# A change to a kernel

A Trainium2 kernel in raw Bass. Each change is traced through the code before it is run; then its result is given, and at the end why.

## The inputs

From the reference program:

~~~python
D_MODEL = 1024
BATCH = 1
SEQ = 512
DEPTH = 2
CHUNK = 64
Q_BLOCK = 128
N_MIXERS = 2
N_MLA_LAYERS = (DEPTH + 1) // 2
N_GDN_LAYERS = DEPTH // 2
MLA_HEADS = D_MODEL // 128
MLA_NOPE = 128
MLA_ROPE = 64
MLA_V = 128
MLA_Q_LORA = 3 * D_MODEL // 8
MLA_KV_LORA = D_MODEL // 4
ROPE_THETA = 10000.0
GDN_HEADS = D_MODEL // 128
GDN_DK = 128
GDN_DV = 128
GDN_CONV = 4
D_FF = 4 * D_MODEL
NORM_EPS = 1e-6
MAX_POS_OFFSET = 65536
kernel_name = 'hybrid_mla_gdn_sandwich_adaln'
~~~

The reference program's inputs, by name, type and shape:

~~~text
x: float32 [1, 512, 1024]
c: float32 [1, 1024]
positions: int32 [1, 512]
ada_w: float32 [2, 1024, 6144]
ada_b: float32 [2, 6144]
sandwich_g: float32 [2, 4, 1024]
mla_w_in: float32 [1, 1024, 704]
mla_q_norm_g: float32 [1, 384]
mla_kv_norm_g: float32 [1, 256]
mla_w_uq: float32 [1, 384, 1536]
mla_w_ukv: float32 [1, 256, 2048]
mla_w_o: float32 [1, 1024, 1024]
gdn_w_in: float32 [1, 1024, 4112]
gdn_conv_w: float32 [1, 4, 3072]
gdn_a_log: float32 [1, 8]
gdn_dt_bias: float32 [1, 8]
gdn_out_norm_g: float32 [1, 128]
gdn_w_o: float32 [1, 1024, 1024]
ffn_w1: float32 [2, 1024, 4096]
ffn_w2: float32 [2, 4096, 1024]
~~~

## The kernel

This version passes the check below. Parts that the changes do not touch are left out, as marked.

~~~python
from contextlib import ExitStack
import numpy as np
import concourse.bass as bass
from concourse import mybir
F32 = mybir.dt.float32
F32R = mybir.dt.float32r
I32 = mybir.dt.int32
ALU = mybir.AluOpType
ACT = mybir.ActivationFunctionType
AX = mybir.AxisListType
P = 128
D = 1024
SEQ = 512
KD = D // P
# ... lines 15 to 21 stand in the diff
NOPE = 128
KQ = Q_LORA // P
# ... lines 24 to 28 left out
QKV_W = 3 * D
ATT_SCALE = float((NOPE + ROPE) ** -0.5)
MASKED = -1e30
# ... lines 32 to 34 left out
V_CONV = V_SW + 64
N_VEC = V_CONV + 96
C_ID, C_TRI, C_MASK = 0, P, 2 * P
C_FREQ = C_MASK + LEVELS * P // 2
C_SIGN, C_EARLY, C_LATE = C_FREQ + 1, C_FREQ + 2, C_FREQ + 2 + P
N_CONST = C_LATE + P
def constants():
    out = np.zeros((P, N_CONST), np.float32)
    j, c = np.arange(P)[:, None], np.arange(P)[None, :]
# ... lines 44 to 50 stand in the diff
    freq = ROPE_THETA ** (-np.arange(half) / half)
    out[:, C_FREQ] = freq[np.arange(P) % half]
    out[:, C_SIGN] = np.where(np.arange(P) % ROPE < half, -1.0, 1.0)
# ... lines 54 to 61 left out
def build(nc, a, out):
# ... lines 63 to 67 left out
    with root:
        sems = {}
        def sem(name):
            if name not in sems:
                sems[name] = root.enter_context(nc.semaphore(name))
            return sems[name]
        def sb(stack, name, shape, dt=F32, side="left"):
            return stack.enter_context(nc.sbuf_tensor(name, shape, dt, side=side))
        bank = [root.enter_context(nc.psum_tensor(f"bank{i}", [P, 512], F32)) for i in range(8)]
# ... lines 77 to 82 left out
        const = sb(root, "const", [P, N_CONST])
# ... lines 84 to 89 left out
        ident = const[:, C_ID:C_ID + P]
        w_loaded = [sem("w_loaded0"), sem("w_loaded1")]
        w_hi_ready, w_lo_ready, tile_done = sem("w_hi_ready"), sem("w_lo_ready"), sem("tile_done")
        def load_weights(sp, n, src, g=0):
            if n >= 2:
                sp.wait_ge(w_lo_ready, n - 1 + 8 * g)
            at = 0
            for part in src if isinstance(src, list) else [src]:
                k, cols = part.shape[1:]
                dst = w_raw[n % 2][:, 0:size[n]].rearrange("p (k n) -> p k n", k=k)[:, :, at:at + cols]
# ... lines 100 to 106 left out
        def rest_weights(dve, n, g=0):
            dve.wait_ge(w_hi_ready, n + 1 + 8 * g)
            dve.tensor_tensor(w_lo[n % 2][:, 0:size[n]], w_raw[n % 2][:, 0:size[n]],
                              w_hi[n % 2][:, 0:size[n]].bitcast(F32), ALU.subtract).then_inc(w_lo_ready, 1)
# ... lines 111 to 119 left out
        def src_of(n):
            if n == N_UQ - 1:
                w, at = rows(a["mla_w_in"][0], KD), 256 * n
# ... lines 123 to 125 left out
            if n < N_UKV:
                w, at = rows(a["mla_w_uq"][0], KQ), 2 * (NOPE + ROPE) * (n - N_UQ)
# ... lines 128 to 135 left out
            if n < N_GWO:
                kind = (n - N_GDN) // 4
                at = 256 * ((n - N_GDN) % 4) + (D, 0, 2 * D, QKV_W + 2 * HEADS)[kind]
# ... lines 139 to 160 left out
        def load_ada(sp, m, g=0):
# ... lines 162 to 356 left out
        rope_t = [sb(low_stack, f"rope_t{i}", [P, SEQ], side="right") for i in range(2)]
# ... lines 358 to 515 left out
                def step(ins, n):
                    ins.then_inc(angle_step, 1)
                    dve.wait_ge(angle_step, n)
# ... lines 519 to 582 left out
        with nc.Block() as block:
# ... lines 584 to 631 left out
            def _(act):
                for n in range(N_UQ, N_WO):
                    round_weights(act, n + 1)
                    for i in range(2 if n < N_UKV else 8):
# ... lines 636 to 640 left out
                        else:
                            dst = v_tok[:, i - 4, 512 * (n - N_UKV):512 * (n - N_UKV + 1)]
# ... lines 643 to 660 left out
        with ExitStack() as st, nc.Block() as block:
# ... lines 662 to 665 left out
            inv_ready, prob_ready, turned, turned_copied = sem("inv_ready"), sem("prob_ready"), sem("turned"), sem("turned_copied")
# ... lines 667 to 763 left out
        def out_projection_parts(name, n0, s_hi, s_lo, ada_at, edge, s_ready=None):
# ... lines 765 to 833 left out
        def mlp(name, l, n0, f_hi, f_lo, with_ada):
# ... lines 835 to 838 left out
            relu = [sb(u_stack, f"{name}_relu{i}", [P, SEQ], side="right") for i in range(2)]
            usq = [sb(u_stack, f"{name}_usq{i}", [P, SEQ], side="right") for i in range(2)]
# ... lines 841 to 851 left out
            with nc.Block() as block:
# ... lines 853 to 927 left out
                def _(dve):
# ... lines 929 to 931 left out
                    def body(g, final):
                        for j in range(8):
# ... lines 934 to 947 left out
                            else:
                                for i in range(2):
# ... lines 950 to 952 left out
                                    dve.tensor_tensor(y[:, t - 8], y[:, t - 8], bank[4 + t % 2][:],
                                                      ALU.add).then_inc(y_added, 1)
# ... lines 955 to 958 left out
                            if not final or (j < 7 and n0 + 24 + j + 2 < N_END):
                                rest_weights(dve, n0 + j + 2, g)
                    groups(dve, body)
# ... lines 962 to 970 stand in the diff
            return v.unsqueeze(1).to_broadcast([P, TT, P])
        def over_cols(v):
            return v.unsqueeze(2).to_broadcast([P, TT, P])
        def halves(v, l, which):
            m = 1 << l
            return v.rearrange("p (b two m) -> p b two m", two=2, m=m)[:, :, which, :]
        def packed(v, l):
            return v.rearrange("p (b m) -> p b m", m=1 << l)
        def gdn(h_hi, h_lo):
            st = ExitStack()
            kt, ke, lt, inv_t, inv = (sb(st, v, [P, HEADS, SEQ]) for v in ("kt", "ke", "lt", "inv_t", "inv"))
            work = sb(st, "work", [P, 4, SEQ])
            state = sb(st, "state", [P, HEADS, P])
            v_conv = sb(st, "v_conv", [P, 2, SEQ])
            (g_, beta, g_cum, e_g, e_end, to_end, key_sq, key_ln, key_inv, g_key, kb_scale, ke_scale, q_eps, o_rms) = (
# ... lines 986 to 997 stand in the diff
            head_in = inv[:, 6, 320:336].rearrange("p (i h) -> p i h", h=HEADS)
            ba_f = inv[0:2 * HEADS, 7, :]
# ... lines 1000 to 1018 stand in the diff
                sem("scan_" + v) for v in ("o", "up", "state", "o_squared", "o_kept", "o_summed", "oz"))
            on_mean, on_root, on_inv, on_rows, on_scaled, on_hi, on_rest = (
                sem("on_" + v) for v in ("mean", "root", "inv", "rows", "scaled", "hi", "rest"))
# ... lines 1022 to 1028 left out
            def conv_dst(T):
                return kt[:, T] if T < FIRST_Q else q[:, T - FIRST_Q] if T < FIRST_V else v_conv[:, T % 2]
            def conv_tap(T, j):
                at = V_CONV + 24 * j + 8 * (1, 0, 2)[T // 8] + T % 8
# ... lines 1033 to 1038 stand in the diff
                    sp.dma_start(w_ba, rows(a["gdn_w_in"][0], KD)[:, :, QKV_W:QKV_W + 2 * HEADS]).then_inc(gate_in, 16)
                    for i, name in enumerate(("gdn_a_log", "gdn_dt_bias")):
                        sp.dma_start(head_in[:, i], a[name].to_broadcast([P, HEADS])).then_inc(gate_in, 16)
                    for n in (n0, n0 + 1):
                        load_weights(sp, n + 2, src_of(n + 2))
# ... lines 1044 to 1061 stand in the diff
                    sp.dma_start(x[:].rearrange("p k t -> p (k t)"), x_kept).then_inc(x_back, 16)
                    op_sp(sp, 1)
                @block.tensor
                def _(pe):
                    def project(T, k):
                        if k == 0:
                            pe.wait_ge(w_lo_ready, n0 + T // 2 + 1)
                            if T - 2 >= FIRST_Z:
                                pe.wait_ge(z_done, T - 2 - FIRST_Z + 1)
# ... lines 1071 to 1078 left out
                    def sum_of(T):
                        pe.wait_ge(head_squared, T + 1)
                        if T == GROUP or T == FIRST_Q:
                            pe.wait_ge(norm_dve, 1 if T == GROUP else 5)
                        for t in range(TT):
                            at = 32 * (T // 8) + HEADS * t + T % 8
# ... lines 1085 to 1087 left out
                    def turn_k(h):
                        pe.wait_ge(conv_silu, h + 1)
                        pe.wait_ge(norm_dve, 4 if h < GROUP else 8)
                        pe.wait_ge(gate_step, 14)
                        pe.wait_ge(gate_act, 3)
                        if h:
                            pe.wait_ge(k_used, 2 * h)
                        for t in range(TT):
                            pe.transpose(row_bank[:, P * t:P * t + P], kb_scale[:, t, h:h + 1].to_broadcast([P, P]), ident)
                        for t in range(TT):
                            last = pe.transpose(k_bank[:, P * t:P * t + P], kt[:, h, P * t:P * t + P], ident)
# ... lines 1099 to 1118 stand in the diff
                            pe.wait_ge(v_scaled, h)
                        else:
                            pe.wait_ge(k_used, 2 * HEADS)
# ... lines 1122 to 1164 stand in the diff
                        if t == 1 and g == 0:
                            pe.wait_ge(v_scaled, HEADS)
# ... lines 1167 to 1172 left out
                    def new_values(t, g):
# ... lines 1174 to 1183 stand in the diff
                            r = work[:, g, P * i:P * i + P] if t else vb[:, h, 0:P]
                            last = pe.matmul(vn_bank[:, P * i:P * i + P], inv_t[:, h, P * t:P * t + P], r, start=True,
                                             stop=True)
                        last.then_inc(vn_ready, 1)
                    def outputs(t, g):
                        pe.wait_ge(vn_copied, 2 * t + g + 1)
# ... lines 1190 to 1196 stand in the diff
                            vn = work[:, 2 + g, P * i:P * i + P]
# ... lines 1198 to 1209 left out
                    def sum_outputs(t, g):
# ... lines 1211 to 1213 left out
                        for i, h in enumerate(heads_of(g)):
                            at = HEADS * t + h
# ... lines 1216 to 1228 left out
                    for T in range(2, SCAN_AT):
                        if 0 <= T - 3 < FIRST_V:
                            sum_of(T - 3)
                        if T == 6:
# ... lines 1233 to 1269 stand in the diff
                                last = pe.transpose(bank[2][:, 16 * t:16 * t + 16], ba_f[:, P * t:P * t + P],
                                                    ident[0:2 * HEADS, 0:2 * HEADS])
                            last.then_inc(gate_pe, 1)
                    def fill(s0, s1):
                        for s in range(s0, s1):
# ... lines 1275 to 1281 stand in the diff
                        if t:
# ... lines 1283 to 1310 left out
                    op_pe(pe)
# ... lines 1312 to 1340 stand in the diff
                        part = slice(0, P * (TT - 1))
                        pool.tensor_tensor(vb[:, h, part], vb[:, h, part], z[:, h, part], ALU.mult).then_inc(oz_ready, 1)
                    op_pool(pool)
                @block.scalar
                def _(act):
# ... lines 1346 to 1352 stand in the diff
                        act.wait_ge(conv_step, 3 * T + 3)
                        act.activation(conv_dst(T), conv_dst(T), ACT.Silu).then_inc(conv_silu, 1)
                    def square(T):
                        act.wait_ge(conv_silu, T + 1)
# ... lines 1357 to 1359 left out
                    def key_norm(g):
                        act.wait_ge(norm_dve, 4 * g + 1)
                        act.activation(group_of(key_ln, g), group_of(key_sq, g), ACT.Ln).then_inc(norm_act, 1)
                        act.wait_ge(norm_act, 2 * g + 1)
# ... lines 1364 to 1378 stand in the diff
                        act.activation(w_ba_hi[:], w_ba, ACT.Copy).then_inc(gate_act, 1)
# ... lines 1380 to 1450 left out
                def _(dve):
                    def step(ins, n):
                        ins.then_inc(gate_step, 1)
                        dve.wait_ge(gate_step, n)
# ... lines 1455 to 1457 left out
                    def convolve(T):
                        dve.wait_ge(conv_first, T + 1)
                        dst, ps = conv_dst(T), bank[T % 2]
                        for j in range(1, CONV):
                            if j > 1:
                                dve.wait_ge(conv_step, 3 * T + j - 1)
                            dve.scalar_tensor_tensor(dst[:, j:], ps[:, 0:SEQ - j], conv_tap(T, CONV - 1 - j), dst[:, j:],
                                                     ALU.mult, ALU.add).then_inc(conv_step, 1)
# ... lines 1466 to 1469 left out
                    def key_scales(g):
                        dve.wait_ge(norm_act, 2 * g + 2)
                        dve.wait_ge(gate_act, 9)
                        dve.scalar_tensor_tensor(group_of(g_key, g), group_of(key_ln, g), 0.5, group_of(g_cum, g),
                                                 ALU.mult, ALU.add).then_inc(norm_dve, 1)
# ... lines 1475 to 1478 left out
                    def scale_keys(h):
# ... lines 1480 to 1482 left out
                        dve.tensor_tensor(kb[:, h], kt[:, h], row_bank[:], ALU.mult).then_inc(k_used, 1)
                        dve.tensor_tensor(tiles4(ke[:, h]), tiles4(k_bank[:]), over_cols(ke_scale[:, :, h]),
                                          ALU.mult).then_inc(k_used, 1)
# ... lines 1486 to 1529 stand in the diff
                            step(dve.tensor_tensor(t_, ba[:, :, HEADS:], bias, ALU.add), 2)
                            step(dve.scalar_tensor_tensor(abs_, t_, -1.0, t_, ALU.mult, ALU.max), 3)
                            step(dve.tensor_scalar(t_, t_, 0.0, None, ALU.max), 4)
                        if T == 5:
                            dve.wait_ge(gate_pe, 3)
# ... lines 1535 to 1559 stand in the diff
                            step(dve.scalar_tensor_tensor(e_, u_, -1.0, e_, ALU.add, ALU.subtract), 6)
# ... lines 1561 to 1576 left out
                        if T == 18:
                            dve.wait_ge(head_summed, FIRST_V)
# ... lines 1579 to 1590 stand in the diff
                        last.then_inc(r_ready, 1)
                    def next_state(t, g):
                        dve.wait_ge(up_ready, 2 * t + g + 1)
                        if t == 0:
                            dve.tensor_copy(state[:, GROUP * g:GROUP * g + GROUP], tiles4(up_bank_[:])).then_inc(state_ready, 1)
# ... lines 1596 to 1610 left out
                    for g in range(2):
                        dve.wait_ge(o_squared, 6 + g + 1)
                        dve.wait_ge(z_done, HEADS)
                        part = (slice(None), slice(GROUP * g, GROUP * g + GROUP), slice(P * (TT - 1), SEQ))
# ... lines 1615 to 1635 left out
        def h_pair(name):
            st = ExitStack()
# ... lines 1638 to 1701 left out
~~~

## The check

Each version is built for the chip and then run in the instruction-level simulator with its race detector on. The run must end, and the outputs must be finite and agree with the reference within bounds. A version can fail by a data race, a semaphore race, a deadlock, NaN or inf, wrong values, a read of memory that it has not written, or a refusal by the build. The simulator fills memory that was never written with NaN and refuses most reads of bytes that still belong to an earlier tile.

## Change 1, to the kernel above

~~~diff
--- before.py
+++ after.py
@@ -15,7 +15,7 @@
 TT = SEQ // P
 HEADS = 8
 CHUNK = 64
-LEVELS = 7
+LEVELS = 3
 Q_LORA = 384
 KV_LORA = 256
 ROPE = 64
@@ -44,7 +44,7 @@
     out[:, C_ID:C_ID + P] = j == c
     out[:, C_TRI:C_TRI + P] = j <= c
     for l in range(LEVELS):
-        m = 1 << l
+        m = 16 << l
         block = np.arange(P // 2)[None, :] // m
         out[:, C_MASK + l * P // 2:C_MASK + (l + 1) * P // 2] = (j // (2 * m) == block) & (j // m % 2 == 1)
     half = ROPE // 2
@@ -962,9 +962,11 @@
             u_stack.close()
         N_TILES = 24
         FIRST_Q, FIRST_V, FIRST_Z = 8, 16, 24
-        UNITS = HEADS // 2
         GROUP = HEADS // 2
-        K_AT, GRAM_AT, V_AT, INV_AT, SCAN_AT = 8, 11, 19, 19, 26
+        K_AT, GRAM_AT, QUERY_AT, V_AT, SCAN_AT = 8, 9, 11, 19, 26
+        GATHER_AT, BLOCK_AT, LEVEL_AT = (12, 16), (14, 18), (18, 22)
+        BLOCK, PITCH = 16, 17 * 16
+        PARKED = (0, 1, 4, 5)
         def tiles4(v):
             return v.rearrange("p (t c) -> p t c", t=TT)
         def over_tiles(v):
@@ -986,12 +988,17 @@
                 sb(st, v, [P, TT, HEADS]) for v in (
                     "g_", "beta", "g_cum", "e_g", "e_end", "to_end", "key_sq", "key_ln", "key_inv", "g_key", "kb_scale",
                     "ke_scale", "q_eps", "o_rms"))
+            y16 = sb(st, "y16", [P, PITCH])
+            small = state[:].rearrange("p h c -> p (h c)")
+            u16, tmp16, t16 = small[:, 0:PITCH], small[:, PITCH:PITCH + 512], small[:, PITCH + 512:PITCH + 576]
             w_ba_hi = sb(st, "w_ba_hi", [P, KD, 2 * HEADS], F32R)
             w_ba_lo = sb(st, "w_ba_lo", [P, KD, 2 * HEADS], F32R)
             kb, q, aq, vb, z = x, y, kt, lt, inv
             o_hi, o_lo = h_hi, h_lo
             x_kept = nc.dram_tensor("x_kept", (P, KD * SEQ), F32, kind="Internal").ap()
             v_kept = nc.dram_tensor("v_kept", (HEADS, P, SEQ), F32, kind="Internal").ap()
+            u_kept = nc.dram_tensor("u_kept", (2, 8, 4 * TT, BLOCK * BLOCK), F32, kind="Internal").ap()
+            y_kept = nc.dram_tensor("y_kept", (2, 2, 8, 4 * TT, BLOCK * BLOCK), F32, kind="Internal").ap()
             hf, xr = [lt[:, i] for i in range(2)], [lt[:, 2 + i] for i in range(2)]
             t_, abs_, e_, u_, ln_ = (inv[:, 6, 32 * i:32 * i + 32].rearrange("p (t h) -> p t h", h=HEADS) for i in range(5))
             ba = inv[:, 6, 256:320].rearrange("p (t h) -> p t h", h=2 * HEADS)
@@ -1000,19 +1007,22 @@
             w_ba = inv[:, 5, 0:KD * 2 * HEADS].rearrange("p (k n) -> p k n", n=2 * HEADS)
             k_bank, row_bank, norm_bank = bank[2], bank[3], bank[7]
             grow_bank, kk_bank, qk_bank = bank[4], bank[5], bank[6]
-            w_bank, step_bank, step_t_bank = bank[4], bank[5], bank[6]
+            w_bank, step_bank, step_t_bank = bank[4], bank[5], bank[3]
             ks_bank, vn_bank, up_bank_, o_bank = bank[2], bank[3], bank[4], (bank[5], bank[6])
             gate_in, gate_step, gate_act, gate_pe = sem("gate_in"), sem("gate_step"), sem("gate_act"), sem("gate_pe")
             conv_first, conv_step, conv_silu = sem("conv_first"), sem("conv_step"), sem("conv_silu")
             head_squared, head_summed = sem("head_squared"), sem("head_summed")
             norm_dve, norm_act = sem("norm_dve"), sem("norm_act")
             k_turned, k_used = sem("k_turned"), sem("k_used")
-            gram, diff, gram_exp, masked, q_decayed, gram_out = (
-                sem("gram_" + v) for v in ("ready", "diff", "exp", "masked", "q_decayed", "out"))
+            gram, diff, gram_exp, masked, q_decayed, lt_ready, qk_ready, aq_ready = (
+                sem("gram_" + v) for v in ("ready", "diff", "exp", "masked", "q_decayed", "lt", "qk", "aq"))
+            blocks_out, blocks_in, back_out, y_init, block_step, block_done = (
+                sem("block_" + v) for v in ("out", "in", "back_out", "init", "step", "done"))
+            blocks_back = [sem(f"block_back{i}") for i in range(2)]
             v_turned_, v_scaled, x_out = (sem("v_" + v) for v in ("tok", "scaled", "x_out"))
             v_out, v_back = ([sem(f"v_{v}{i}") for i in range(2)] for v in ("out", "back"))
-            inv_set, work_zero, w_ready, w_masked, step_ready, stepped = (
-                sem("inv_" + v) for v in ("set", "zero", "w_ready", "w_masked", "step_ready", "stepped"))
+            inv_zero, work_zero, w_ready, w_masked, step_ready, stepped = (
+                sem("inv_" + v) for v in ("zeroed", "work_zero", "w_ready", "w_masked", "step_ready", "stepped"))
             z_done, ks_ready, r_ready, vn_ready, vn_copied = (
                 sem("scan_" + v) for v in ("z_done", "ks", "r", "vn", "vn_copied"))
             o_ready, up_ready, state_ready, o_squared, o_kept, o_summed, oz_ready = (
@@ -1033,6 +1043,13 @@
                 return vec[:, at:at + 1]
             def heads_of(g):
                 return range(GROUP * g, GROUP * g + GROUP)
+            def diagonal(v, g, b):
+                return v[BLOCK * b:BLOCK * b + BLOCK, GROUP * g:GROUP * g + GROUP, :].rearrange(
+                    "p h (t c) -> p (h t) c", c=P)[:, :, BLOCK * b:BLOCK * b + BLOCK]
+            def square_of(v, m, i, j):
+                v = v.rearrange("p (b s) -> p b s", s=2 * m * (BLOCK + 1))
+                at = BLOCK * i + j
+                return v[:, :, at:at + BLOCK * m].rearrange("p b (i w) -> p b i w", w=BLOCK)[:, :, :, 0:m]
             with nc.Block() as block:
                 @block.sync
                 def _(sp):
@@ -1044,18 +1061,41 @@
                     sp.wait_ge(x_new, 2 * KD)
                     sp.dma_start(x_kept, x[:].rearrange("p k t -> p (k t)")).then_inc(x_out, 16)
                     for T in range(1, 2 * 16 - 2):
+                        if T in GATHER_AT:
+                            g = GATHER_AT.index(T)
+                            sp.wait_ge(lt_ready, GROUP * g + GROUP)
+                            for b in range(8):
+                                sp.dma_start(u_kept[g, b].rearrange("n (j i) -> j n i", i=BLOCK), diagonal(lt, g, b)).then_inc(
+                                    blocks_out, 16)
+                            sp.wait_ge(blocks_out, 16 * 8 * (g + 1))
+                            if g:
+                                sp.wait_ge(block_done, 2)
+                            sp.dma_start(u16[:, 0:BLOCK * BLOCK], u_kept[g].rearrange("b n s -> (b n) s")).then_inc(blocks_in, 16)
+                        if T in BLOCK_AT:
+                            g = BLOCK_AT.index(T)
+                            for i, v in enumerate((y16, u16)):
+                                sp.wait_ge(block_done, 2 * g + i + 1)
+                                sp.dma_start(y_kept[g, i].rearrange("b n s -> (b n) s"), v[:, 0:BLOCK * BLOCK]).then_inc(
+                                    back_out, 16)
+                            sp.wait_ge(back_out, 32 * (g + 1))
+                            sp.wait_ge(inv_zero, 2 * (g + 1))
+                            for b in range(8):
+                                for i, v in enumerate((inv_t, inv)):
+                                    sp.dma_start(diagonal(v, g, b), y_kept[g, i, b].rearrange("n (j i) -> j n i", i=BLOCK)).then_inc(
+                                        blocks_back[g], 16)
                         h = T + 1 - V_AT
-                        if 0 <= h < HEADS - 1:
+                        if h in PARKED:
                             sp.wait_ge(v_scaled, h + 1)
                             sp.dma_start(v_kept[h], v_conv[:, h % 2]).then_inc(v_out[h % 2], 16)
                         if T % 2 and n0 + (T + 3) // 2 < N_GWO:
                             n = n0 + (T + 3) // 2
                             load_weights(sp, n + 2, src_of(n + 2))
-                        if T == 25:
-                            for h in range(HEADS - 1):
-                                sp.wait_ge(w_ready, UNITS * 6 + h // 2 + 1)
-                                sp.wait_ge(v_out[h % 2], 16 * (h // 2 + 1))
-                                sp.dma_start(vb[:, h], v_kept[h]).then_inc(v_back[h // GROUP], 16)
+                        if T in (LEVEL_AT[0] + 3, LEVEL_AT[1] + 3):
+                            g = (T - LEVEL_AT[0]) // 4
+                            for i in range(2):
+                                sp.wait_ge(w_ready, 6 * g + 5)
+                                sp.wait_ge(v_out[i], 16 * (g + 1))
+                                sp.dma_start(vb[:, GROUP * g + i], v_kept[GROUP * g + i]).then_inc(v_back[g], 16)
                     load_weights(sp, N_GWO + 2, src_of(N_GWO + 2))
                     sp.wait_ge(x_out, 16)
                     sp.wait_ge(ks_ready, 6)
@@ -1099,20 +1139,24 @@
                         last.then_inc(k_turned, 1)
                     def gram_of(h):
                         pe.wait_ge(k_used, 2 * h + 1)
-                        pe.wait_ge(conv_silu, FIRST_Q + h + 1)
                         if h:
-                            pe.wait_ge(gram_exp, 2 * h)
-                            pe.wait_ge(gram_out, 2 * h)
+                            pe.wait_ge(gram_exp, 2 * h - 1)
+                            pe.wait_ge(lt_ready, h)
                         for t in range(TT):
                             last = pe.transpose(grow_bank[:, P * t:P * t + P], g_cum[:, t, h:h + 1].to_broadcast([P, P]), ident)
                         last.then_inc(gram, 1)
                         for t in range(TT):
                             tok = slice(P * t, P * t + P)
-                            pe.matmul(kk_bank[:, tok], kt[:, h, tok], kb[:, h, tok], start=True, stop=True)
+                            last = pe.matmul(kk_bank[:, tok], kt[:, h, tok], kb[:, h, tok], start=True, stop=True)
+                        last.then_inc(gram, 1)
+                    def query_of(h):
+                        pe.wait_ge(conv_silu, FIRST_Q + h + 1)
+                        if h:
+                            pe.wait_ge(aq_ready, h)
                         for t in range(TT):
                             tok = slice(P * t, P * t + P)
                             last = pe.matmul(qk_bank[:, tok], kt[:, h, tok], q[:, h, tok], start=True, stop=True)
-                        last.then_inc(gram, 1)
+                        last.then_inc(qk_ready, 1)
                     def turn_v(h):
                         pe.wait_ge(conv_silu, FIRST_V + h + 1)
                         if h:
@@ -1122,43 +1166,44 @@
                         for t in range(TT):
                             last = pe.transpose(k_bank[:, P * t:P * t + P], v_conv[:, h % 2, P * t:P * t + P], ident)
                         last.then_inc(v_turned_, 1)
-                    def off_blocks(l, u):
-                        at = UNITS * l + u
+                    def off_blocks(s, u):
+                        g, l, at = s // 3, 4 + s % 3, 2 * s + u
                         if at:
                             pe.wait_ge(w_masked, at)
                         else:
                             pe.wait_ge(gram_exp, 2 * HEADS)
-                            pe.wait_ge(inv_set, 2 * HEADS)
-                        if l:
-                            pe.wait_ge(stepped, at - UNITS + 1)
+                        if s % 3:
+                            pe.wait_ge(stepped, at - 1)
                         else:
-                            pe.wait_ge(gram_out, 2 * (2 * u + 2))
+                            pe.wait_ge(blocks_back[g], 16 * 16)
                         for i in range(2):
+                            h = GROUP * g + 2 * u + i
                             for t in range(TT):
                                 half = P // 2 * (TT * i + t)
                                 tok = slice(P * t, P * t + P)
-                                last = pe.matmul(packed(w_bank[:, half:half + P // 2], l), lt[:, 2 * u + i, tok],
-                                                 halves(inv[:, 2 * u + i, tok], l, 0), start=True, stop=True)
+                                last = pe.matmul(packed(w_bank[:, half:half + P // 2], l), lt[:, h, tok],
+                                                 halves(inv[:, h, tok], l, 0), start=True, stop=True)
                         last.then_inc(w_ready, 1)
-                    def step_blocks(l, u):
-                        at = UNITS * l + u
+                    def step_blocks(s, u):
+                        g, l, at = s // 3, 4 + s % 3, 2 * s + u
                         pe.wait_ge(w_masked, at + 1)
-                        if u < 2:
-                            pe.wait_ge(work_zero, 2 * l + u + 1)
+                        pe.wait_ge(work_zero, at + 1)
                         if at:
                             pe.wait_ge(stepped, at)
                         else:
-                            pe.wait_ge(gram_out, 2 * HEADS)
+                            pe.wait_ge(lt_ready, HEADS)
+                            pe.wait_ge(k_used, 2 * HEADS)
                         for i in range(2):
+                            h = GROUP * g + 2 * u + i
                             for t in range(TT):
                                 half = P // 2 * (TT * i + t)
                                 tok = slice(P * t, P * t + P)
-                                w = work[:, 2 * (u % 2) + i, tok]
+                                w = work[:, 2 * u + i, tok]
                                 if l < 6:
-                                    pe.matmul(packed(step_bank[:, half:half + P // 2], l), inv_t[:, 2 * u + i, tok],
+                                    pe.matmul(packed(step_bank[:, half:half + P // 2], l), inv_t[:, h, tok],
                                               halves(w, l, 0), start=True, stop=True)
                                 last = pe.matmul(packed(step_t_bank[:, half:half + P // 2], l), w,
-                                                 halves(inv_t[:, 2 * u + i, tok], l, 1), start=True, stop=True)
+                                                 halves(inv_t[:, h, tok], l, 1), start=True, stop=True)
                         last.then_inc(step_ready, 1)
                     def state_keys(t, g):
                         pe.wait_ge(state_ready, 2 * (t - 1) + g + 1)
@@ -1174,10 +1219,9 @@
                         if t:
                             pe.wait_ge(r_ready, 2 * (t - 1) + g + 1)
                         else:
-                            pe.wait_ge(stepped, UNITS * 6 + 2 * g + 2)
-                            pe.wait_ge(v_back[g], 16 * (4 if g == 0 else 3))
-                            if g:
-                                pe.wait_ge(v_scaled, HEADS)
+                            pe.wait_ge(stepped, 12)
+                            pe.wait_ge(v_back[g], 32)
+                            pe.wait_ge(v_scaled, HEADS)
                         if 2 * t + g:
                             pe.wait_ge(vn_copied, 2 * t + g)
                         for i, h in enumerate(heads_of(g)):
@@ -1190,7 +1234,7 @@
                         if t:
                             pe.wait_ge(o_kept, 2 * (t - 1) + g + 1)
                         else:
-                            pe.wait_ge(stepped, UNITS * 7)
+                            pe.wait_ge(aq_ready, HEADS)
                             pe.wait_ge(q_decayed, HEADS)
                         tok = slice(P * t, P * t + P)
                         for i, h in enumerate(heads_of(g)):
@@ -1233,37 +1277,34 @@
                             pe.wait_ge(gate_step, 12)
                             pe.matmul(bank[3][:, 0:32], const[:, C_TRI:C_TRI + P], flat32(g_[:]), start=True, stop=True)
                             pe.matmul(bank[3][:, 32:64], ones[:], flat32(g_[:]), start=True, stop=True).then_inc(gate_pe, 1)
-                        l = T - INV_AT
+                        at = -1
+                        for g in range(2):
+                            if LEVEL_AT[g] <= T < LEVEL_AT[g] + 3:
+                                at = 3 * g + T - LEVEL_AT[g]
                         project(T, 0)
                         if 0 <= T - V_AT:
                             turn_v(T - V_AT)
-                        if l >= 0:
-                            off_blocks(l, 0)
+                        if at >= 0:
+                            off_blocks(at, 0)
                         project(T, 1)
                         if 0 <= T - K_AT < HEADS:
                             turn_k(T - K_AT)
-                        if l > 0:
-                            step_blocks(l - 1, 3)
                         project(T, 2)
-                        if l >= 0:
-                            off_blocks(l, 1)
+                        if at >= 0:
+                            off_blocks(at, 1)
                         project(T, 3)
                         if 0 <= T - GRAM_AT < HEADS:
                             gram_of(T - GRAM_AT)
-                        if l >= 0:
-                            step_blocks(l, 0)
+                        if at >= 0:
+                            step_blocks(at, 0)
                         project(T, 4)
-                        if l >= 0:
-                            off_blocks(l, 2)
                         project(T, 5)
-                        if l >= 0:
-                            step_blocks(l, 1)
+                        if 0 <= T - QUERY_AT < HEADS:
+                            query_of(T - QUERY_AT)
+                        if at >= 0:
+                            step_blocks(at, 1)
                         project(T, 6)
-                        if l >= 0:
-                            off_blocks(l, 3)
                         project(T, 7)
-                        if l >= 0:
-                            step_blocks(l, 2)
                         if T == 2:
                             pe.wait_ge(gate_act, 2)
                             for t in range(TT):
@@ -1275,7 +1316,6 @@
                             project(SCAN_AT + s // KD, s % KD)
                     fill(0, 1)
                     turn_v(HEADS - 1)
-                    step_blocks(6, 3)
                     fill(1, 3)
                     for t in range(TT):
                         s = 12 * t
@@ -1312,29 +1352,44 @@
                 @block.gpsimd
                 def _(pool):
                     edge_pool(pool, 1, hf)
-                    for h in range(HEADS):
-                        pool.tensor_copy(tiles4(inv_t[:, h]), over_tiles(ident)).then_inc(inv_set, 1)
+                    def first_y():
+                        pool.memset(y16[:], 0.0).then_inc(y_init, 1)
+                        pool.wait_ge(y_init, 3 if filled else 1)
+                        pool.memset(y16[:, 0:PITCH:BLOCK + 1], 1.0).then_inc(y_init, 1)
+                    filled = False
+                    first_y()
                     pool.wait_ge(gate_step, 15)
                     pool.wait_ge(gate_act, 9)
-                    for h in range(HEADS):
-                        pool.tensor_copy(tiles4(inv[:, h]), over_tiles(ident)).then_inc(inv_set, 1)
-                    for h in range(HEADS):
-                        d = tiles4(work[:, h % 2])
-                        pool.wait_ge(diff, h + 1)
-                        pool.affine_select(d, d, pattern=[[0, TT], [1, P]], compare_op=ALU.is_ge, fill=MASKED, base=0,
-                                           channel_multiplier=-1).then_inc(masked, 1)
-                        pool.wait_ge(gram_exp, 2 * h + 1)
-                        pool.wait_ge(gram, 2 * h + 2)
-                        pool.tensor_tensor(q[:, h], q[:, h], work[:, 2 + h % 2], ALU.mult).then_inc(q_decayed, 1)
-                    pool.wait_ge(gram_out, 2 * HEADS)
-                    pool.wait_ge(q_decayed, HEADS)
-                    for b in range(2):
-                        pool.memset(work[:, 2 * b:2 * b + 2], 0.0).then_inc(work_zero, 1)
-                    for l in range(1, 7):
-                        for b in range(2):
-                            pool.wait_ge(step_ready, UNITS * (l - 1) + 2 + b + 1)
-                            w = halves(work[:, 2 * b:2 * b + 2].rearrange("p i c -> p (i c)"), l, 1)
-                            pool.memset(w, 0.0).then_inc(work_zero, 1)
+                    for T in range(GRAM_AT, 26):
+                        h = T - GRAM_AT
+                        if h < HEADS:
+                            d = tiles4(inv[:, h])
+                            pool.wait_ge(diff, h + 1)
+                            pool.affine_select(d, d, pattern=[[0, TT], [1, P]], compare_op=ALU.is_ge, fill=MASKED, base=0,
+                                               channel_multiplier=-1).then_inc(masked, 1)
+                        h = T - QUERY_AT
+                        if 0 <= h < HEADS:
+                            pool.wait_ge(gram_exp, 2 * h + 1)
+                            pool.wait_ge(qk_ready, h + 1)
+                            pool.tensor_tensor(q[:, h], q[:, h], inv_t[:, h], ALU.mult).then_inc(q_decayed, 1)
+                        if T in (BLOCK_AT[0] + 1, BLOCK_AT[1] + 1):
+                            g = (T - BLOCK_AT[0]) // (BLOCK_AT[1] - BLOCK_AT[0])
+                            pool.wait_ge(q_decayed, GROUP * (g + 1))
+                            pool.memset(inv_t[:, GROUP * g:GROUP * g + GROUP], 0.0).then_inc(inv_zero, 1)
+                            pool.wait_ge(aq_ready, GROUP * (g + 1))
+                            pool.memset(inv[:, GROUP * g:GROUP * g + GROUP], 0.0).then_inc(inv_zero, 1)
+                            if g == 0:
+                                pool.wait_ge(back_out, 32)
+                                filled = True
+                                first_y()
+                        for g in range(2):
+                            if LEVEL_AT[g] - 1 <= T < LEVEL_AT[g] + 2:
+                                at = 3 * g + T - LEVEL_AT[g] + 1
+                                for u in range(2):
+                                    if at:
+                                        pool.wait_ge(step_ready, 2 * (at - 1) + u + 1)
+                                    w = halves(work[:, 2 * u:2 * u + 2].rearrange("p i c -> p (i c)"), 4 + at % 3, 1)
+                                    pool.memset(w, 0.0).then_inc(work_zero, 1)
                     for h in range(HEADS):
                         pool.wait_ge(z_done, h + 1)
                         pool.wait_ge(o_kept, 4 + h // GROUP + 1)
@@ -1346,7 +1401,11 @@
                     def first_tap(T):
                         act.wait_ge(tile_done, tile0 + T + 1)
                         if T >= FIRST_V + 2:
-                            act.wait_ge(v_out[T % 2], 16 * ((T - FIRST_V) // 2))
+                            h = T - FIRST_V - 2
+                            if h in PARKED:
+                                act.wait_ge(v_out[h % 2], 16 * (PARKED.index(h) // 2 + 1))
+                            else:
+                                act.wait_ge(v_turned_, h + 1)
                         act.activation(conv_dst(T), bank[T % 2][:], ACT.Identity, scale=conv_tap(T, CONV - 1)).then_inc(
                             conv_first, 1)
                     def silu(T):
@@ -1364,15 +1423,13 @@
                         act.activation(group_of(key_inv, g), group_of(key_ln, g), ACT.Exp, scale=-0.5).then_inc(norm_act, 1)
                     def decays(h):
                         act.wait_ge(diff, h + 1)
-                        if h >= 2:
-                            act.wait_ge(q_decayed, h - 1)
-                        act.activation(work[:, 2 + h % 2], grow_bank[:], ACT.Exp).then_inc(gram_exp, 1)
+                        act.activation(inv_t[:, h], grow_bank[:], ACT.Exp).then_inc(gram_exp, 1)
                         act.wait_ge(masked, h + 1)
-                        act.activation(work[:, h % 2], work[:, h % 2], ACT.Exp).then_inc(gram_exp, 1)
+                        act.activation(inv[:, h], inv[:, h], ACT.Exp).then_inc(gram_exp, 1)
                     def silu_z(h):
                         T = FIRST_Z + h
                         act.wait_ge(tile_done, tile0 + T + 1)
-                        act.wait_ge(w_ready, UNITS * 6 + h // 2 + 1)
+                        act.wait_ge(w_ready, 6 * (h // GROUP) + 6)
                         act.activation(z[:, h], bank[T % 2][:], ACT.Silu).then_inc(z_done, 1)
                     def round_ba():
                         act.wait_ge(gate_in, 48)
@@ -1486,44 +1543,85 @@
                     def differences(h):
                         dve.wait_ge(gram, 2 * h + 1)
                         dve.wait_ge(norm_dve, 2 if h < GROUP else 6)
-                        dve.tensor_tensor(tiles4(work[:, h % 2]), tiles4(grow_bank[:]), over_cols(g_key[:, :, h]),
+                        dve.tensor_tensor(tiles4(inv[:, h]), tiles4(grow_bank[:]), over_cols(g_key[:, :, h]),
                                           ALU.subtract).then_inc(diff, 1)
-                    def decayed(h):
+                    def decayed_keys(h):
                         dve.wait_ge(gram_exp, 2 * h + 2)
                         dve.wait_ge(gram, 2 * h + 2)
-                        dve.tensor_tensor(lt[:, h], work[:, h % 2], kk_bank[:], ALU.mult).then_inc(gram_out, 1)
-                        dve.tensor_tensor(aq[:, h], work[:, h % 2], qk_bank[:], ALU.mult).then_inc(gram_out, 1)
+                        dve.tensor_tensor(lt[:, h], inv[:, h], kk_bank[:], ALU.mult).then_inc(lt_ready, 1)
+                    def decayed_queries(h):
+                        dve.wait_ge(qk_ready, h + 1)
+                        dve.tensor_tensor(aq[:, h], inv[:, h], qk_bank[:], ALU.mult).then_inc(aq_ready, 1)
+                    def invert_blocks(g):
+                        base = 20 * g
+                        done = [base]
+                        def step(ins):
+                            ins.then_inc(block_step, 1)
+                            done[0] += 1
+                            dve.wait_ge(block_step, done[0])
+                        dve.wait_ge(blocks_in, 16 * (g + 1))
+                        dve.wait_ge(y_init, 2 * g + 2)
+                        y, u = y16[:], u16
+                        step(dve.tensor_copy(square_of(y, 1, 0, 1), square_of(u, 1, 0, 1)))
+                        prod2 = t16[:, 0:16].rearrange("p (b i j) -> p b i j", b=4, i=2)
+                        more2 = t16[:, 16:32].rearrange("p (b i j) -> p b i j", b=4, i=2)
+                        for left, right, out in ((square_of(u, 2, 0, 2), square_of(y, 2, 2, 2), prod2),
+                                                 (square_of(y, 2, 0, 0), prod2, square_of(y, 2, 0, 2))):
+                            a_, b_ = ([left[:, :, :, k:k + 1].to_broadcast([P, 4, 2, 2]),
+                                       right[:, :, k:k + 1, :].to_broadcast([P, 4, 2, 2])] for k in range(2))
+                            step(dve.tensor_tensor(tmp16[:, 0:16].rearrange("p (b i j) -> p b i j", b=4, i=2), *a_, ALU.mult))
+                            step(dve.tensor_tensor(more2, *b_, ALU.mult))
+                            step(dve.tensor_tensor(out, tmp16[:, 0:16].rearrange("p (b i j) -> p b i j", b=4, i=2), more2, ALU.add))
+                        for m in (4, 8):
+                            nb = BLOCK // (2 * m)
+                            prod = t16[:, 0:nb * m * m].rearrange("p (b i j) -> p b i j", b=nb, i=m)
+                            for left, right, out in ((square_of(u, m, 0, m), square_of(y, m, m, m), prod),
+                                                     (square_of(y, m, 0, 0), prod, square_of(y, m, 0, m))):
+                                for b in range(nb):
+                                    t = tmp16[:, m * m * m * b:m * m * m * (b + 1)].rearrange("p (i j k) -> p i j k", i=m, j=m)
+                                    step(dve.tensor_tensor(t, left[:, b].unsqueeze(2).to_broadcast([P, m, m, m]),
+                                                           right[:, b].rearrange("p k j -> p j k").unsqueeze(1).to_broadcast(
+                                                               [P, m, m, m]), ALU.mult))
+                                    step(dve.reduce_sum(out[:, b], t, AX.X))
+                        flat = y[:, 0:BLOCK * BLOCK].rearrange("p (j i) -> p j i", i=BLOCK)
+                        turned = u[:, 0:BLOCK * BLOCK].rearrange("p (i j) -> p j i", i=BLOCK)
+                        dve.tensor_copy(turned, flat).then_inc(block_done, 2)
                     def scale_values(h):
                         dve.wait_ge(v_turned_, h + 1)
-                        dst = v_conv[:, h % 2] if h < HEADS - 1 else vb[:, h]
-                        if h == HEADS - 1:
-                            dve.wait_ge(w_ready, UNITS * 7)
+                        dst = v_conv[:, h % 2] if h in PARKED else vb[:, h]
+                        if h not in PARKED:
+                            dve.wait_ge(w_ready, 6 * (h // GROUP) + 6)
                         dve.tensor_tensor(tiles4(dst), tiles4(k_bank[:]), over_cols(beta[:, :, h]), ALU.mult).then_inc(v_scaled, 1)
-                    def mask_off(l, u):
-                        at = UNITS * l + u
+                    def mask_off(s, u):
+                        l, at = 4 + s % 3, 2 * s + u
                         dve.wait_ge(w_ready, at + 1)
-                        if l == 0 and u < 2:
-                            dve.wait_ge(work_zero, u + 1)
-                        if at >= 2:
+                        if s:
                             dve.wait_ge(step_ready, at - 1)
                         m = 1 << l
                         half = P // 2
-                        w = work[:, 2 * (u % 2):2 * (u % 2) + 2].rearrange("p i (t b two m) -> p (i t) b two m", t=TT, two=2, m=m)
-                        mask = const[:, C_MASK + half * l:C_MASK + half * l + half].rearrange("p (b m) -> p b m", m=m)
+                        w = work[:, 2 * u:2 * u + 2].rearrange("p i (t b two m) -> p (i t) b two m", t=TT, two=2, m=m)
+                        mask = const[:, C_MASK + half * (l - 4):C_MASK + half * (l - 3)].rearrange("p (b m) -> p b m", m=m)
                         dve.tensor_tensor(w[:, :, :, 0, :], w_bank[:].rearrange("p (i b m) -> p i b m", i=8, m=m),
                                           mask.unsqueeze(1).to_broadcast([P, 8, half // m, m]), ALU.mult).then_inc(w_masked, 1)
-                    def add_steps(l, u):
-                        dve.wait_ge(step_ready, UNITS * l + u + 1)
+                    def add_steps(s, u):
+                        g, l = s // 3, 4 + s % 3
+                        dve.wait_ge(step_ready, 2 * s + u + 1)
+                        h = GROUP * g + 2 * u
                         if l < 6:
-                            part = halves(inv[:, 2 * u:2 * u + 2].rearrange("p i c -> p (i c)"), l, 0)
+                            part = halves(inv[:, h:h + 2].rearrange("p i c -> p (i c)"), l, 0)
                             dve.tensor_tensor(part, part, packed(step_bank[:], l), ALU.add)
-                        part = halves(inv_t[:, 2 * u:2 * u + 2].rearrange("p i c -> p (i c)"), l, 1)
+                        part = halves(inv_t[:, h:h + 2].rearrange("p i c -> p (i c)"), l, 1)
                         dve.tensor_tensor(part, part, packed(step_t_bank[:], l), ALU.add).then_inc(stepped, 1)
                     edge_dve(dve, 1, (0, 5), (1, 0), hf, xr, h_hi, h_lo, n0 + 1, rest_ba)
                     for T in range(FIRST_Z + 1):
-                        l = T + 1 - INV_AT
+                        at = -1
+                        for g in range(2):
+                            if LEVEL_AT[g] <= T + 1 < LEVEL_AT[g] + 3:
+                                at = 3 * g + T + 1 - LEVEL_AT[g]
                         if 0 <= T - GRAM_AT < HEADS:
-                            decayed(T - GRAM_AT)
+                            decayed_keys(T - GRAM_AT)
+                        if 0 <= T - QUERY_AT < HEADS:
+                            decayed_queries(T - QUERY_AT)
                         if T == 2:
                             dve.wait_ge(gate_act, 3)
                             bias = head_in[:, 1:2].to_broadcast([P, TT, HEADS])
@@ -1535,25 +1633,22 @@
                             step(dve.tensor_copy(flat32(g_cum[:]), bank[3][:, 0:32]), 13)
                             step(dve.tensor_copy(flat32(e_end[:]), bank[3][:, 32:64]), 14)
                             step(dve.tensor_tensor(to_end[:], e_end[:], g_cum[:], ALU.subtract), 15)
-                        if l < 0:
-                            convolve(T)
-                            if T % 2:
-                                rest_weights(dve, n0 + T // 2 + 2)
-                        if l >= 0:
+                        if 0 <= T + 1 - V_AT:
                             scale_values(T + 1 - V_AT)
-                            mask_off(l, 0)
-                            if l:
-                                add_steps(l - 1, 3)
-                            mask_off(l, 1)
-                            add_steps(l, 0)
+                        if at < 0:
                             if T < FIRST_Z:
                                 convolve(T)
-                            mask_off(l, 2)
-                            add_steps(l, 1)
-                            mask_off(l, 3)
-                            add_steps(l, 2)
-                            if T % 2:
-                                rest_weights(dve, n0 + T // 2 + 2)
+                        else:
+                            mask_off(at, 0)
+                            mask_off(at, 1)
+                            if T < FIRST_Z:
+                                convolve(T)
+                            add_steps(at, 0)
+                            add_steps(at, 1)
+                        if T % 2:
+                            rest_weights(dve, n0 + T // 2 + 2)
+                        if T in BLOCK_AT:
+                            invert_blocks(BLOCK_AT.index(T))
                         if T == 3:
                             dve.wait_ge(gate_act, 5)
                             step(dve.tensor_scalar(u_, e_, 1.0, None, ALU.add), 5)
@@ -1579,12 +1674,11 @@
                             dve.tensor_scalar(flat32(q_eps[:]), norm_bank[:, 32:64], P * EPS, P * EPS * EPS, ALU.mult,
                                               ALU.add).then_inc(norm_dve, 1)
                     scale_values(HEADS - 1)
-                    add_steps(6, 3)
                     rest_weights(dve, n0 + 14)
                     def residual(t, g):
                         dve.wait_ge(ks_ready, 2 * (t - 1) + g + 1)
                         if t == 1:
-                            dve.wait_ge(v_back[g], 16 * (4 if g == 0 else 3))
+                            dve.wait_ge(v_back[g], 32)
                         for i, h in enumerate(heads_of(g)):
                             last = dve.scalar_tensor_tensor(work[:, g, P * i:P * i + P], ks_bank[:, P * i:P * i + P],
                                                             e_g[:, t, h:h + 1], vb[:, h, P * t:P * t + P], ALU.mult, ALU.add)
~~~

### Trace

1. Hunks in order.
 - Constants: LEVELS 7→3, mask `m = 16 << l`.
 - Schedule: UNITS and INV_AT go. QUERY_AT, GATHER_AT (12,16), BLOCK_AT (14,18), LEVEL_AT (18,22), PITCH 272 and PARKED arrive.
 - Buffers: `y16`; `u16`, `tmp16`, `t16` as views of `state`; DRAM `u_kept`, `y_kept`. `step_t_bank` moves to bank 3.
 - Semaphores: lt_ready, qk_ready, aq_ready, block_*, block_back0/1, inv_zero.
 - SP: gather, write-back and scatter of the diagonal blocks, plus fewer parked v heads.
 - PE: gram split in two, levels only 4 to 6, waits renumbered.
 - Pool: y16 fill, masking in inv, zeroing of inv_t and inv.
 - ACT: exps land in inv_t and inv.
 - DVE: `invert_blocks`, renumbered mask and add steps, new loop order.

2. Views. `small` is 8*128 = 1024 columns. u16 takes 0..271, tmp16 272..783, t16 784..847, so all fit. `square_of` for m=1 cuts s=34, eight pieces; m=2 s=68, four; m=4 s=136, two; m=8 s=272, one. Piece b of m starts at 34*m*b, which is row 2mb, column 2mb of a 16-wide matrix. The farthest slice is m=8, i=j=8: 136..264, inside 272. Does u16's unwritten tail 256..271 get read? The elements picked have row and column at most 15, index at most 255, and the DMA fills 0..255. Nothing unwritten is touched.

3. Gather. `diagonal(lt, g, b)` gives [16 partitions, 16 (h t), 16]. The target `u_kept[g, b]` viewed "n (j i) -> j n i" has the same shape. The reload "(b n) s" is [128, 256]. SP at T=12 waits `lt_ready` 4, and DVE's `decayed_keys` for T=9..12 supply it. `blocks_out` 128 is waited before the reload, so the DRAM read follows the write.

4. Algebra. Is the sign right? The old and new levels add the product inv·(L·inv). The block code starts from identity, copies u[0,1], then forms Y00·(U01·Y11) and places it at (0,m). The same plus sign holds, with upper triangles for inv_t. `turned` writes u[16i+j] = y[16j+i], the transpose, and this goes to inv. The orientation is correct. Diagonal elements of lt are never selected.

5. y16 fill. First call: memset, y_init 1; wait 1; the stride-17 memset writes 16 ones, y_init 2. Group 0 waits `2 * g + 2` = 2. The second call follows `back_out` 32, so the DMA read of y16 is done; it brings y_init to 3, waits 3, then 4. Group 1 waits 4, which is met.

6. Completion of the inverse. The final copy adds 2 to `block_done`. SP waits 1 and 2 for g=0, and would wait 3 and 4 for g=1. The y writes were each waited before the final copy, so the first DMA cannot see stale bytes.

7. DVE's own chain: `base = 20 * g`, `done = [base]`, and each `step` adds one to `block_step`, then waits for the running count. Is 20 the number of steps in a call?
 - The first copy: 1.
 - The m=2 loop: two (left, right, out) rounds, each with mult, mult, add: 6, total 7.
 - m=4: nb = 16/8 = 2; two rounds, two b, a mult and a reduce each: 8, total 15.
 - m=8: nb = 16/16 = 1; two rounds, one b, two steps: 4, total 19.
 - The last `tensor_copy` is not wrapped in `step`; it increments `block_done` only.

 So a call makes 19 increments.

8. Run both calls. g=0: waits 1, 2, ... 19, each matched by its increment; block_step ends at 19. g=1, at DVE's T=18: done starts at 20. The first copy raises block_step from 19 to 20, done becomes 21, and `dve.wait_ge(block_step, 21)` is issued. The next increment belongs to the instruction behind that wait, on the same in-order queue. Does any other printed engine increment `block_step`? SP, PE, Pool and ACT lines name block_done, block_step's neighbours and block_back, never block_step; the name is new in this diff, so older omitted lines do not carry it. The wait cannot be met.

9. Is g=1 reached? At T=16 SP waits lt_ready 8 (DVE T=16, heads 0..7), then `block_done` 2, already there. `blocks_in` reaches 32. Pool's second `first_y` at T=15 waits q_decayed 4, aq_ready 4 (DVE T=11..14) and back_out 32; all arrive. SP's scatter at T=14 waits inv_zero 2, which the same Pool trip gives. PE T=18 `off_blocks(0, u)` waits blocks_back[0] 256 = 16 DMAs of 16; DVE T=17 masks and adds. Nothing in the printed lines stops DVE before its T=18 call.

10. Races before that point.
 - grow_bank: gram_of(h) waits `gram_exp` 2h-1, the exp of head h-1 from the bank, which itself followed diff h. Both readers are done.
 - kk_bank: lt_ready h. qk_bank: aq_ready h.
 - inv zeroing: aq_ready 4 comes after the lt product in DVE order, and that order plus its completion count covers both reads. inv_t zeroing: q_decayed 4 covers the only reader.
 - u16 reload for g=1: SP waited back_out 32 at T=14, so the DMA reading u16 has landed.
 - bank 3: `step_blocks` for s=0 waits k_used 16, which comes after the last read of row_bank.
 - work: Pool clears half 1, DVE writes half 0, and PE waits both counts.

 The gate scratch in inv[5..7] is overwritten by differences(5) and later, after key_scales has waited gate_act 9. The edge phase's last use of banks and lt lies in omitted lines; nothing is claimed there.

11. Legality: the block operands have three free dimensions, the same number as the mask multiply, all fp32 in SBUF. The 272-column y16 adds 1088 bytes per partition; the total cannot be formed from the printed lines, but removed tensors are none and growth is small.

12. Weighing. The certain fault is the count: 19 steps against a base of 20, leaving DVE at 20 waiting for 21 in the second block inversion. It holds on every schedule. Downstream, SP waits for block_done 3, PE for w_masked and blocks_back[1], so all stop. An earlier race is only possible through unseen lines. The forecast is a deadlock.

Verdict before the run: it deadlocks (chance of passing: 3 in 100).

### Result

The version deadlocked.

~~~text
DeadlockException: Deadlock detected!
simulate(): machine quiescent with 56 timeline(s) still parked — deadlock:
  core 0 I-5728: parked on SemWait { wait: SyncWait { sync_type: semaphore, id: 211, ant_name: Some("block_done"), wait_mode: sem_ge_imm, wait_value: Some(3), wait_reg: None }, receive_overhead_ns: 0 }
  core 0 I-6800: parked on SemWait { wait: SyncWait { sync_type: semaphore, id: 226, ant_name: Some("inv_stepped"), wait_mode: sem_ge_imm, wait_value: Some(3), wait_reg: None }, receive_overhead_ns: 29 }
  core 0 I-7958: parked on SemWait { wait: SyncWait { sync_type: semaphore, id: 225, ant_name: Some("inv_step_ready"), wait_mode: sem_ge_imm, wait_value: Some(4), wait_reg: None }, receive_overhead_ns: 35 }
[cut]
~~~

## Trying a fix

PE has passed `w_masked` 4 and waits in `step_blocks(1, 1)` for `stepped` 3, so DVE stands before `add_steps(1, 0)` completes, earlier than `invert_blocks(1)`. That is a cycle. `convolve(18)` needs `first_tap(18)`, which needs `v_out[0]` 16. SP parks head 0 at T=18 only after waiting for `block_done` 3, which `invert_blocks(1)` gives at the end of DVE's T=18. Pool waits for `step_ready` 4 behind PE. DVE's and ACT's lines are cut. The new `BLOCK_AT` section in front of the parking set it off. SP must park before that wait, which keeps DVE's order. Steps 7 and 8 found a second deadlock, hidden behind this one: 19 counted steps against base 20. The base must be 19.

~~~diff
--- before.py
+++ after.py
@@ -1072,4 +1072,8 @@
                                 sp.wait_ge(block_done, 2)
                             sp.dma_start(u16[:, 0:BLOCK * BLOCK], u_kept[g].rearrange("b n s -> (b n) s")).then_inc(blocks_in, 16)
+                        h = T + 1 - V_AT
+                        if h in PARKED:
+                            sp.wait_ge(v_scaled, h + 1)
+                            sp.dma_start(v_kept[h], v_conv[:, h % 2]).then_inc(v_out[h % 2], 16)
                         if T in BLOCK_AT:
                             g = BLOCK_AT.index(T)
@@ -1084,8 +1088,4 @@
                                     sp.dma_start(diagonal(v, g, b), y_kept[g, i, b].rearrange("n (j i) -> j n i", i=BLOCK)).then_inc(
                                         blocks_back[g], 16)
-                        h = T + 1 - V_AT
-                        if h in PARKED:
-                            sp.wait_ge(v_scaled, h + 1)
-                            sp.dma_start(v_kept[h], v_conv[:, h % 2]).then_inc(v_out[h % 2], 16)
                         if T % 2 and n0 + (T + 3) // 2 < N_GWO:
                             n = n0 + (T + 3) // 2
@@ -1554,5 +1554,5 @@
                         dve.tensor_tensor(aq[:, h], inv[:, h], qk_bank[:], ALU.mult).then_inc(aq_ready, 1)
                     def invert_blocks(g):
-                        base = 20 * g
+                        base = 19 * g
                         done = [base]
                         def step(ins):
~~~

At T=18 SP now needs only `v_scaled` 1, which DVE gives before `convolve(18)`; the tap, `add_steps` and the second inversion can follow. That inversion starts its count at 19 and ends at 38. `inv_zero` 4 needs only `aq_ready` and `q_decayed` 8, so the scatter adds no cycle. No buffer grows. The second group, its levels and the scan are reached for the first time, and a race or wrong values there remain possible. Chance of passing: 76 in 100.

The patched version passed the check.

The patched version was not run on a chip. The pass confirms that parking and count together end both deadlocks; neither hunk was tested alone. It cures them and gives up no overlap: `block_done` 3 already followed `v_scaled` 1 in DVE's order. "`inv_zero` 4 needs only `aq_ready` and `q_decayed` 8" is too narrow: Pool's T=18 first waits for `step_ready` 1 and 2, which PE supplies beforehand.

## Why change 1 failed

The rule comes from the code and the message: a queue is held at a wait while every increment behind it waits too, so a wait may not stand ahead of what its own producer needs. The old kernel had the `v_kept` DMA with no block wait ahead of it. A running count across calls must likewise start from the increments already made. A chip would hang as well, since the waits are real semaphores.

The trace in hindsight. The outcome was forecast from a fault that the run never reached. Steps 7 and 8 decided it; their count of 19 is right and names a real second deadlock, which the patched version mends too.

Step 2 is false in one detail: the slice that ends at 264 is not the farthest. In `square_of(y, 2, 2, 2)` the last piece starts at 204 and its slice runs 238..270, still inside 272, so the step's conclusion holds.

Step 9 is false: "Nothing in the printed lines stops DVE before its T=18 call". `convolve(18)` stops it, through `first_tap(18)`.

Step 12 is false: "leaving DVE at 20 waiting for 21". DVE never entered the second inversion, and `block_step` stayed at 19. Its "PE for w_masked and blocks_back[1]" is false too: PE parked on `inv_stepped`.

Step 10 left the edge phase open as unprinted; the patched version leaves those lines unchanged and passed under the race detector, so the check finds no race there.

To carry over. When a change puts a new wait ahead of an existing increment on one queue, such as that of a DMA, follow the increment's semaphore through the other engines and check that none of them must pass it before producing what the new wait asks for. Check this even after one certain deadlock has been found.
